# A change to a kernel

A Trainium2 kernel in Tile. Each change is traced through the code before it is run; then its result is given, and at the end why.

## The inputs

From the reference program:

~~~python
D_MODEL = 1024
BATCH = 1
SEQ = 256
DEPTH = 2
HEAD_DIM = 64
NSA_Q_HEADS = 6
NSA_KV_HEADS = 2
NSA_HPG = NSA_Q_HEADS // NSA_KV_HEADS
NSA_WIDTH = NSA_Q_HEADS * HEAD_DIM
N_BRANCH = 3
NSA_KV_COLS = N_BRANCH * 2 * NSA_KV_HEADS * HEAD_DIM
CMP_BLOCK = 32
CMP_STRIDE = 16
CMP_HIDDEN = 64
SEL_BLOCK = 64
SEL_TOP_N = 16
WINDOW = 512
FORCE_SCORE = 1.0e4
GLA_HEADS = 6
GLA_DK = 32
GLA_DV = 64
GLA_WIDTH = GLA_HEADS * GLA_DV
GLA_GATE_RANK = 16
GLA_GATE_NORM = 16.0
GLA_CHUNK = 64
POOL_WINDOWS = (2, 4, 8, 16)
POOL_GROUPS = 4
POOL_GROUP = 64
POOL_WIDTH = POOL_GROUPS * POOL_GROUP
MIX_WIDTH = NSA_WIDTH + GLA_WIDTH + POOL_WIDTH
SPLIT_SIZES = (NSA_WIDTH, NSA_KV_COLS, NSA_Q_HEADS * N_BRANCH,
               GLA_HEADS * GLA_DK, GLA_HEADS * GLA_DK, GLA_WIDTH, GLA_GATE_RANK, GLA_WIDTH,
               POOL_WIDTH)
P_IN = sum(SPLIT_SIZES)
D_FF = 4 * D_MODEL
ROPE_THETA = 500000.0
ROPE_DIM = HEAD_DIM // 4
Q_BLOCK = 128
SEL_Q_BLOCK = 32
LN_EPS = 1e-5
CONV_A = 4
def setup_inputs(seed=0):
    out = dict(first_inputs(seed))
    for name, value in second_inputs(seed + 1).items():
        if name != "x":
            out[name + "_2"] = value
    return out
def setup_inputs(seed=0):
    import zlib
    import numpy as np
    out = dict(_drawn_inputs(seed))
    spreads = {}
    factors = {'gla_b_gate': 8.0,
     'gla_norm_g': 8.0,
     'pool_scale': 8.0,
     'l0_lru_b_a_2': 39.829,
     'l0_lru_b_x_2': 8.0,
     'l0_ffn_conv_b_2': 5.399,
     'l1_ssm_conv_b_2': 7.753,
     'l1_ffn_conv_b_2': 8.0,
     'cmp_pos': 4.088}
    for name, (base, spread) in spreads.items():
        noise = np.random.default_rng([zlib.crc32(name.encode()), seed]).standard_normal(out[name].shape)
        drawn = base * np.exp(spread * noise) if base else spread * noise
        out[name] = __import__('jax').numpy.asarray(drawn.astype(out[name].dtype))
    for name, factor in factors.items():
        out[name] = (out[name] * factor).astype(out[name].dtype)
    return out
~~~

## The kernel

This version passes the check below. Parts that the changes do not touch are left out, as marked.

~~~python
from contextlib import ExitStack
import numpy as np
import concourse.bass as bass
import concourse.tile as tile
from concourse import mybir
F32 = mybir.dt.float32
F32R = mybir.dt.float32r
U32 = mybir.dt.uint32
AF = mybir.ActivationFunctionType
OP = mybir.AluOpType
AX = mybir.AxisListType
PSUM = bass.MemoryType.PSUM
L = 2
D = 1024
T1 = 256
NEG = -1.0e30
ALPHA = float(4.0 ** 0.25)
LN_EPS = 1e-5
WARM = 12
EPS = 1e-6
def _fm_chunks(w, per):
    k, m = w.shape
    n = m // (128 * per)
    a = w.reshape(k // 128, 128, n, per, 128)
    return np.ascontiguousarray(a.transpose(2, 1, 3, 0, 4)).reshape(n, 128, -1)
def _row_chunks(w, nk):
    k, m = w.shape
    a = w.reshape(k // (128 * nk), nk, 128, m)
    return np.ascontiguousarray(a.transpose(0, 2, 1, 3)).reshape(k // (128 * nk), 128, -1)
def _cols(v):
    return np.ascontiguousarray(np.asarray(v).reshape(-1, 128).T)
OFF = np.cumsum([0, 384, 768, 18, 192, 192, 384, 16, 384, 256])
# ... lines 33 to 46 left out
TM, FMC = _w_in_groups()
TMC = [len(g) for g in TM]
# ... lines 49 to 114 left out
def view(ap, off, dims):
    return bass.AP(tensor=ap.tensor, offset=ap.offset + off, ap=[list(ap.ap[0])] + [list(d) for d in dims])
def weights(a):
    def all_(name, piece=1024):
        for i in range(a[name].shape[0]):
            yield name, i, piece
# ... lines 121 to 149 left out
class Kern:
    def __init__(self, ctx, tc, a, vecs, nvec):
        self.ctx, self.tc, self.nc, self.a, self.vecs = ctx, tc, tc.nc, a, vecs
        E = ctx.enter_context
        self.const = E(tc.tile_pool(name="const", bufs=1))
        self.wraw = E(tc.tile_pool(name="wraw", bufs=3))
        self.whl = E(tc.tile_pool(name="whl", bufs=5))
        self.pp = E(tc.tile_pool(name="pp", bufs=1, space=PSUM))
        self.gi = 0
        self.nvec = nvec
        self.epst = {}
        self.order, self.raws = weights(a), []
    def tables(self, name, behind=None):
        with self.tc.issue_after(behind.ins) if behind else ExitStack():
            self.nc.scalar.preload_act_table_set(name)
    def eps(self, v):
        if v not in self.epst:
            t = self.const.tile([128, 1], F32, name=f"c{len(self.epst)}")
            self.nc.vector.memset(t, v)
            self.epst[v] = t
        return self.epst[v]
    def cload(self, name, pool=None, eng=None):
        ap = self.a[name]
        t = (pool or self.const).tile(list(ap.shape), F32, name=name)
        (eng or self.nc.sync).dma_start(t, ap)
        return t
    def v(self, name, k=0, p=128):
        o = self.vecs[name] + k
        return self.vec[0:p, o:o + 1]
    BANKS = {"mm": 2, "a": 2, "b": 1, "c": 1, "d": 2}
    GEMM = ("mm", "mm", "a", "a", "b", "c")
    def bank(self, tag="d"):
        return self.pp.tile([128, 512], F32, tag=tag, bufs=self.BANKS[tag], name=tag)
    def mbank(self):
        return self.bank("mm")
    def gbank(self):
        self.gi += 1
        return self.bank(self.GEMM[self.gi % len(self.GEMM)])
    def wchunk(self, ap, piece=1024):
        key, out = self.ready
        assert key == (ap.tensor.name, ap.offset, piece), (key, ap.tensor.name, ap.offset, piece)
        self.advance()
        return out
    def fetch(self):
        nxt = next(self.order, None)
        if nxt:
            name, i, piece = nxt
            ap = self.a[name][i]
            n = ap.shape[-1]
            raw = self.wraw.tile([128, 2048], F32, tag="raw", name="raw")
            self.dma = self.nc.sync.dma_start(raw[:, :n], ap)
            self.raws.append(((ap.tensor.name, ap.offset, piece), raw, n, piece))
    def advance(self):
        nc = self.nc
        if not self.raws:
            return
        key, raw, n, piece = self.raws.pop(0)
        out = []
        for s in range(0, n, piece):
            h = self.whl.tile([128, 1024], F32R, tag="wh", name="wh")[:, :piece]
            l = self.whl.tile([128, 1024], F32R, tag="wl", name="wl")[:, :piece]
            nc.scalar.activation(h, raw[:, s:s + piece], AF.Copy)
            nc.vector.tensor_tensor(l, raw[:, s:s + piece], h, op=OP.subtract)
            out.append((h, l))
        self.ready = key, out
        self.fetch()
    def warm(self, n, x, behind=None):
        with self.tc.issue_after(behind.ins) if behind else ExitStack():
            d = self.bank()
            for _ in range(n):
                self.nc.tensor.matmul(d[:, 0:128], lhsT=x, rhs=x, start=True, stop=True)
    def mm3(self, out, lh, ll, rh, rl, first, last, **kw):
        mm = self.nc.tensor.matmul
        mm(out, lhsT=lh, rhs=rh, start=first, stop=False, **kw)
        mm(out, lhsT=lh, rhs=rl, start=False, stop=False, **kw)
        self.pe = mm(out, lhsT=ll, rhs=rh, start=False, stop=last, **kw)
    def split(self, xh, xl, x):
        self.nc.scalar.activation(xh, x, AF.Copy)
        self.nc.vector.tensor_tensor(xl, x, xh, op=OP.subtract)
    def layernorm(self, pool, h, g, b, xh, xl, after=None, nd=7):
        nc = self.nc
        V, A = nc.vector, nc.scalar
        nt = lambda name: pool.tile([128, 272], F32, name=name, tag=name, bufs=1)[:, :256]
        z0 = nt("z0")
        csb = pool.tile([128, 272], F32R, name="c", tag="u", bufs=2)[:, :256]
        acc = pool.tile([128, 512], F32, name="acc2", tag="acc2", bufs=1)
        state = {}
        def first(k, y):
            if k == 0:
                V.scalar_tensor_tensor(z0, h[:, 0], ALPHA, y, op0=OP.mult, op1=OP.add)
                cp = self.bank()
                nc.tensor.matmul(cp[:, :256], lhsT=self.ones, rhs=z0, start=True, stop=True)
                A.activation(csb, cp[:, :256], AF.Copy, scale=1.0 / 128)
                V.tensor_tensor(h[:, 0], z0, csb, op=OP.subtract)
            else:
                V.scalar_tensor_tensor(h[:, k], h[:, k], ALPHA, y, op0=OP.mult, op1=OP.add)
        def shift(o):
            nc.tensor.matmul(o, lhsT=self.minus, rhs=csb, start=False, stop=True)
        def add(k, y):
            V.tensor_tensor(h[:, k], y, h[:, k], op=OP.add)
        def stats(k):
            sq = pool.tile([128, 272], F32, name="sq", tag="sq", bufs=3)[:, :256]
# ... lines 252 to 294 left out
    def first_block(self, h, after, late):
        with ExitStack() as c:
            E, tc = c.enter_context, self.tc
            self.c1 = E(tc.tile_pool(name="c1", bufs=1))
            xh, xl = (x[:, :, 0:256] for x in self.X)
            nc = self.nc
            z = self.c1.tile([128, 6, 128], F32, name="azero")
# ... lines 302 to 309 left out
            self.vec = self.c1.tile([128, self.nvec[0]], F32, name="vec1")
            nc.sync.dma_start(self.vec, self.a["vec1"])
            self.k1 = k
            def consts(*names):
                for n in names:
                    k[n] = self.cload(n, self.c1)
            self.minus = self.c1.tile([128, 128], F32R, name="minus")
            nc.scalar.activation(self.minus, self.ident, AF.Copy, scale=-1.0)
            self.consts = [lambda: consts("rope", "rst", "icnt"), lambda: consts("ones64", "nmask", "gmask"), late]
            self.S = self.c1.tile([64, 3, 3, 128], F32, name="S")
            nc.gpsimd.memset(self.S, 0.0)
            self.upad = self.c1.tile([128, 2, 272], F32, name="upad")
            nc.gpsimd.memset(self.upad, 0.0)
            for l in range(L):
                with ExitStack() as c2:
                    self.p1 = c2.enter_context(tc.tile_pool(name="p1", bufs=1))
                    self.w1 = c2.enter_context(tc.tile_pool(name="w1", bufs=2))
                    self.mix1(l, h, xh, xl)
                with ExitStack() as c2:
                    self.p1 = c2.enter_context(tc.tile_pool(name="p1f", bufs=1))
                    self.w1 = c2.enter_context(tc.tile_pool(name="w1f", bufs=2))
                    self.ffn1(l, h, xh, xl, after)
    def mix1(self, l, h, xh, xl):
# ... lines 333 to 335 left out
        V, A = nc.vector, nc.scalar
        sm = p1.tile([128, 64 + 64 + 256 + 192], F32, name="sml", tag="sml", bufs=1)
        (nc.scalar if l else nc.sync).dma_start(sm, a[f"sm{l}"])
        cw1 = p1.tile([128, 2, 16, 64], F32, name="cw1", tag="cw1", bufs=1)
# ... lines 340 to 342 left out
        def stage(i):
            if l == 0:
                with self.tc.issue_after(self.dma.ins):
                    self.consts[i]()
                    if i == 1:
                        cw(nc.sync)
        w2, pos, pw, wg2 = sm[:, 0:64], sm[:, 64:128], sm[:, 128:384], sm[0:16, 384:576]
        def tok(n, evac):
            C = TMC[n]
# ... lines 352 to 368 left out
        def fm(n, evac):
            (wh, wl), = self.wchunk(a[f"winf{l}"][n])
            ps = self.mbank()[:, :256]
            for k in range(8):
                s = slice(k * 128, k * 128 + 128)
                self.mm3(ps, wh[:, s], wl[:, s], xh[:, k], xl[:, k], k == 0, k == 7)
            evac(ps)
        def rope(x):
            tab = k1["rope"]
            ra = w1.tile([128, 2, 6, 16], F32, name="ra", tag="ra", bufs=1)
            rb = w1.tile([128, 2, 6, 16], F32, name="rb", tag="rb", bufs=1)
            cosb = view(tab, 0, [[32, 2], [0, 6], [1, 16]])
            sa = view(tab, 16, [[32, 2], [0, 6], [1, 8]])
            sb = view(tab, 24, [[32, 2], [0, 6], [1, 8]])
            V.tensor_tensor(ra, x[:, :, :, 0:16], cosb, op=OP.mult)
            V.tensor_tensor(rb[:, :, :, 0:8], x[:, :, :, 8:16], sa, op=OP.mult)
            V.tensor_tensor(rb[:, :, :, 8:16], x[:, :, :, 0:8], sb, op=OP.mult)
            V.tensor_tensor(x[:, :, :, 0:16], ra, rb, op=OP.add)
        def to_T(dst, src):
            for j in range(3):
                b = self.bank()
                for t in range(2):
                    tr(b[:, t * 128:t * 128 + 128], src[:, t, 2 * j:2 * j + 2].rearrange("p a b -> p (a b)"))
                A.activation(dst[:, j], b[:, :256], AF.Copy)
        mh = p1.tile([128, 8, 256], F32R, name="mh", tag="mh")
        ml = p1.tile([128, 8, 256], F32R, name="ml", tag="ml")
        qsb = p1.tile([128, 2, 6, 64], F32, name="qsb", tag="tb")
        gsb = p1.tile([128, 2, 34], F32, name="gsb", tag="gsb")
        qT = p1.tile([128, 3, 256], F32, name="qT", tag="qT")
        def ev_q(t, ps):
            A.activation(qsb[:, t].rearrange("p a b -> p (a b)"), ps[:, :384], AF.Copy)
            V.tensor_copy(gsb[:, t], ps[:, 384:418])
        tok(1, ev_q)
        stage(0)
        glT = p1.tile([16, 256], F32, name="glT", tag="glT")
# ... lines 404 to 407 left out
        gq = p1.tile([64, 3, 256], F32, name="gq", tag="gq")
        gk = p1.tile([64, 3, 256], F32, name="gk", tag="gk")
        for p in range(3):
            def ev(ps, p=p):
                A.activation(gq[:, p], ps[0:64], AF.Copy)
                A.activation(gk[:, p], ps[64:128], AF.Copy)
            fm(1 + p, ev)
        stage(1)
        G = self.gla_front(l, gq, gk, glT, wg2)
        rope(qsb)
        to_T(qT, qsb)
        sg = p1.tile([128, 2, 18], F32, name="sg", tag="sg")
# ... lines 420 to 422 left out
        pl = p1.tile([128, 2, 256], F32, name="pl", tag="pl")
        ic = k1["icnt"].rearrange("p (a b) -> p a b", a=2)
        for p in range(2):
            u = up[:, p]
            fm(7 + p, lambda ps, u=u: A.activation(u[:, 16:], ps, AF.Copy))
            s2, s4, s8 = (w1.tile([128, 512], F32, name="P", tag="P", bufs=3) for _ in range(3))
# ... lines 429 to 442 left out
            t = w1.tile([128, 256], F32, name="pm", tag="og")
# ... lines 444 to 446 left out
        ksb = p1.tile([128, 2, 6, 64], F32, name="ksb", tag="gos")
        tok(0, lambda t, ps: A.activation(ksb[:, t].rearrange("p a b -> p (a b)"), ps[:, :384], AF.Copy))
        rope(ksb)
        kT = p1.tile([128, 3, 256], F32, name="kT", tag="kT")
        to_T(kT, ksb)
        vcT = p1.tile([128, 256], F32, name="vcT", tag="vcT")
        fm(0, lambda ps: A.activation(vcT, ps, AF.Copy))
        tb = [p1.tile([128, 16, 2, 15], F32, name=f"tb{j}", tag=f"tb{j}") for j in range(2)]
# ... lines 455 to 466 left out
        hx = w1.tile([128, 30], F32, name="hx", tag="hx")
        hu = w1.tile([128, 30], F32, name="hu", tag="hu")
# ... lines 469 to 482 left out
        kc = p1.tile([128, 15], F32, name="kc", tag="kc")
        vc = p1.tile([15, 128], F32, name="vc", tag="vc")
        A.activation(kc, cb[:, 0:15], AF.Copy)
        A.activation(vc, vb[0:15, 0:128], AF.Copy)
        vsb = p1.tile([128, 2, 256], F32, name="vsb", tag="vsb")
        tok(2, lambda t, ps: A.activation(vsb[:, t], ps[:, :256], AF.Copy))
        gv = p1.tile([128, 2, 384], F32, name="gv", tag="tb")
        tok(3, lambda t, ps: A.activation(gv[:, t], ps[:, :384], AF.Copy))
        gos = p1.tile([128, 3, 256], F32, name="gos", tag="gos")
        self.gla_back(l, G, gv, gos)
        self.nsa(l, qT, kT, kc, vsb, vc, sg, mh, ml)
        big = p1.tile([128, 2048], F32, name="big", tag="cw1")
        gs = big[:, 0:768].rearrange("p (a t) -> p a t", a=3)
        for p in range(3):
            og = w1.tile([128, 256], F32, name="og", tag="og")
# ... lines 498 to 504 left out
        def last(m, o):
            add(m, o)
            stats(m)
# ... lines 508 to 510 left out
    def gemm(self, chunks, nk, per, xh, xl, sink, shift=None, N=256, bank=None):
        pp = max(d for d in range(1, per + 1) if per % d == 0 and d * nk <= 8)
        m = 0
        for c in range(chunks.shape[0]):
            for wh, wl in self.wchunk(chunks[c], pp * nk * 128):
                for i in range(pp):
                    o = (bank or self.mbank)()[:, :N]
                    for k in range(nk):
                        s = slice((i * nk + k) * 128, (i * nk + k) * 128 + 128)
                        self.mm3(o, wh[:, s], wl[:, s], xh[:, k], xl[:, k], k == 0, k == nk - 1 and not (m and shift))
                    if m and shift:
                        shift(o)
                    sink(m, o)
                    m += 1
    def ffn1(self, l, h, xh, xl, after):
        nc, a, p1, w1 = self.nc, self.a, self.p1, self.w1
        V, A = nc.vector, nc.scalar
        hh = p1.tile([128, 32, 256], F32R, name="hh", tag="hh")
        hl = p1.tile([128, 32, 256], F32R, name="hl", tag="hl")
        def relu2(m, o):
            r = w1.tile([128, 256], F32, name="r", tag="r")
            v = w1.tile([128, 256], F32, name="v", tag="v")
            A.activation(r, o, AF.Relu)
            V.tensor_tensor(v, r, r, op=OP.mult)
            self.split(hh[:, m], hl[:, m], v)
# ... lines 536 to 548 left out
        for m in range(8):
            o = self.gbank()[:, :256]
            for half in range(2):
                pcs = self.wchunk(a[f"wdn{l}"][m * 2 + half])
                for j in range(16):
                    k = half * 16 + j
                    wh, wl = pcs[j // 8]
                    s = slice((j % 8) * 128, (j % 8) * 128 + 128)
                    self.mm3(o, wh[:, s], wl[:, s], hh[:, k], hl[:, k], k == 0, k == 31 and not m)
            if m:
                shift(o)
# ... lines 560 to 562 left out
    def sigm_from_neg(self, out, nx):
        A = self.nc.scalar
        A.activation(out, nx, AF.Exp)
        A.activation(out, out, AF.Ln, bias=1.0)
        A.activation(out, out, AF.Exp, scale=-1.0)
    def nsa(self, l, qT, kT, kc, vsb, vc, sg, mh, ml):
# ... lines 569 to 572 left out
        for t in range(2):
            W = 128 * (t + 1)
            q = slice(t * 128, t * 128 + 128)
            P = w1.tile([128, 6, 15], F32, name="pc", tag="pc")
# ... lines 577 to 583 left out
            m = w1.tile([128, 6], F32, name="cm", tag="cm")
# ... lines 585 to 594 left out
            for g in range(2):
# ... lines 596 to 598 left out
                cT = w1.tile([15, 384], F32, name="cT", tag="cT", bufs=1)
# ... lines 600 to 602 left out
            for h in range(3):
                for g in range(2):
# ... lines 605 to 607 left out
                    P = w1.tile([128, 512], F32, name="P", tag="P", bufs=3)
                    m = w1.tile([128, 2], F32, name="m2", tag="m2", bufs=4)
                    sm = w1.tile([128, 2], F32, name="s2", tag="s2", bufs=4)
# ... lines 611 to 625 left out
                    PT = w1.tile([128, 512], F32, name="PT", tag="PT", bufs=2)
# ... lines 627 to 634 left out
    def gla_front(self, l, gq, gk, glT, wg2):
        nc, p1, w1, k1 = self.nc, self.p1, self.w1, self.k1
        mm, V, A = nc.tensor.matmul, nc.vector, nc.scalar
        x = p1.tile([64, 3, 256], F32, name="gx", tag="ta")
        y = p1.tile([64, 3, 256], F32, name="gy", tag="gy")
        e = p1.tile([64, 3, 256], F32, name="ge", tag="ge")
        kt = p1.tile([128, 2, 192], F32, name="gkt", tag="gkt")
        dc = p1.tile([64, 3, 4], F32, name="dc", tag="dc")
# ... lines 643 to 669 left out
    def gla_back(self, l, G, gv, gos):
# ... lines 671 to 673 left out
        S = self.S
# ... lines 675 to 689 left out
        for t in range(2):
# ... lines 691 to 712 left out
            sq = w1.tile([128, 3, 128], F32, name="gsq", tag="gsq", bufs=1)
# ... lines 714 to 722 left out
NF = 22
SLOPES = [float(2.0 ** (-8.0 * (i + 1) / 16)) for i in range(16)]
def prep2(i, add, vec):
# ... lines 726 to 772 left out
    vec("dtb", np.tile(g("l1_dt_bias"), 4)[:, None])
    vec("alog", np.tile(g("l1_a_log"), 4)[:, None])
# ... lines 775 to 799 left out
class Kern2(Kern):
    def run(self, out):
        nc, a, tc = self.nc, self.a, self.tc
        E = self.ctx.enter_context
        st = E(tc.tile_pool(name="st", bufs=1))
        self.nrm = E(tc.tile_pool(name="nrm", bufs=1))
        h = st.tile([128, 8, T2], F32, name="h")
        self.X = [st.tile([128, 8, T2], F32R, name=n) for n in ("xh", "xl")]
# ... lines 808 to 816 left out
        v2 = st.tile([128, self.nvec[1]], F32, name="vec2")
        def late():
            nc.sync.dma_start(h[:, :, 0:16], a["metaT"].rearrange("p (k t) -> p k t", k=8))
            nc.sync.dma_start(v2, a["vec2"])
        w = self.vecs["mix_pre_norm0"]
        after, done = self.prenorm(h, lambda k: v2[:, w + k:w + k + 1], 0)
        self.first_block(x, after, late)
        self.vec = v2
        self.yn = E(tc.tile_pool(name="p2", bufs=1)).tile([128, 8, T2], F32, name="yn")
        wv = lambda name: lambda k: self.v(name, k)
        for l in range(2):
# ... lines 828 to 830 left out
            with ExitStack() as c2:
                self.p1 = c2.enter_context(tc.tile_pool(name=f"mx{l}", bufs=1))
                self.w1 = c2.enter_context(tc.tile_pool(name=f"mw{l}", bufs=2))
# ... lines 834 to 839 left out
            with ExitStack() as c2:
                self.p1 = c2.enter_context(tc.tile_pool(name=f"ff{l}", bufs=1))
                self.w1 = c2.enter_context(tc.tile_pool(name=f"fw{l}", bufs=2))
# ... lines 843 to 848 left out
    def rms_rstd(self, sqs, n, N, warm=False):
        nc = self.nc
        st = self.bank()[:, :N]
        for i, s in enumerate(sqs):
            last = nc.tensor.matmul(st, lhsT=self.ones, rhs=s, start=i == 0, stop=i == len(sqs) - 1)
        if warm:
            self.warm(WARM, self.ones, last)
        rs = self.nrm.tile([128, T2], F32, name="rs", tag="rs", bufs=1)[:, :N]
        nc.scalar.activation(rs, st, AF.Ln, scale=1.0 / n, bias=self.eps(EPS))
        self.last = nc.scalar.activation(rs, rs, AF.Exp, scale=-0.5)
        return rs
    def sumsq(self, state, k, x, N):
        nc = self.nc
        sq = self.nrm.tile([128, T2], F32, name="sq", tag="sq", bufs=3)[:, :N]
        nc.scalar.activation(sq, x, AF.Square)
        if k == 0:
            state["a"] = sq
        elif k < 7:
            acc = state["a"] if k > 1 else self.nrm.tile([128, T2], F32, name="acc", tag="acc", bufs=1)[:, :N]
            nc.vector.tensor_tensor(acc, state["a"], sq, op=OP.add)
            state["a"] = acc
        else:
            state["s"] = [state["a"], sq]
    def prenorm(self, h, w, lo):
        nc = self.nc
        N = T2 - lo
        state = {}
        def after(k):
            x = h[:, k, lo:]
            nc.scalar.activation(self.X[0][:, k, lo:], x, AF.Copy, scale=w(k))
            nc.vector.scalar_tensor_tensor(self.X[1][:, k, lo:], x, w(k), self.X[0][:, k, lo:], op0=OP.mult, op1=OP.subtract)
            self.sumsq(state, k, x, N)
        return after, lambda: self.rms_rstd(state["s"], D, N)
    def normalized(self, h, w, rs, lo, z, ks=range(8)):
        N = T2 - lo
        for k in ks:
            u = self.nrm.tile([128, T2], F32, name="u", tag="u", bufs=2)[:, :N]
            self.nc.vector.scalar_tensor_tensor(u, h[:, k, lo:], self.v(w, k), rs, op0=OP.mult, op1=OP.mult)
            self.split(z[0][:, k, lo:], z[1][:, k, lo:], u)
    def scaled(self, o, rs):
        N = o.shape[-1]
        t = self.w1.tile([128, T2], F32, name="so", tag="so", bufs=2)[:, :N]
        self.nc.vector.tensor_tensor(t, o, rs, op=OP.mult)
        return t
    def postnorm(self, h, w, lo):
        nc = self.nc
        N = T2 - lo
        y = self.yn
        state = {}
        def feed(k, ps, first=True, last=True):
            if first:
                if last:
                    self.sumsq(state, k, ps, N)
                nc.scalar.activation(y[:, k, :N], ps, AF.Copy, scale=self.v(w, k) if last else 1.0)
            else:
                state["w"] = True
                nc.vector.tensor_tensor(y[:, k, :N], ps, y[:, k, :N], op=OP.add)
                self.sumsq(state, k, y[:, k, :N], N)
        def finish(after):
            rs = self.rms_rstd(state["s"], D, N, True)
            for k in range(8):
                if "w" in state:
                    nc.vector.scalar_tensor_tensor(y[:, k, :N], y[:, k, :N], self.v(w, k), rs, op0=OP.mult, op1=OP.mult)
                else:
                    nc.vector.tensor_tensor(y[:, k, :N], y[:, k, :N], rs, op=OP.mult)
                nc.vector.tensor_tensor(h[:, k, lo:], h[:, k, lo:], y[:, k, :N], op=OP.add)
                after(k)
        return feed, finish
    def gemm_k(self, chunks, M, x, banks):
        nk = 8 // chunks.shape[0]
        for k in range(8):
            if k % nk == 0:
                pcs = self.wchunk(chunks[k // nk], 1024 if M == 512 else M)
            per = pcs[0][0].shape[-1] // M
            wh, wl = pcs[(k % nk) // per]
            for m, ps in enumerate(banks):
                s = slice((k % per) * M + m * 128, (k % per) * M + m * 128 + 128)
                self.mm3(ps, wh[:, s], wl[:, s], x[0][:, k], x[1][:, k], k == 0, k == 7)
    def ffn2(self, l, h, rs, lo, lo2, feed):
        nc, a, p1, w1 = self.nc, self.a, self.p1, self.w1
        V, A = nc.vector, nc.scalar
        N, N2 = T2 - lo, T2 - lo2
        sh = N - N2
        X = [x[:, :, lo:] for x in self.X]
        z = [p1.tile([128, 8, T2], F32R, name=f"fz{i}") for i in range(2)]
        Z = [x[:, :, lo:] for x in z]
        self.tables("gelu_apprx_tanh_and_others", self.last)
        hh = p1.tile([128, NF, T2], F32R, name="hh2", tag="hh2")
        hl = p1.tile([128, NF, T2], F32R, name="hl2", tag="hl2")
        def conv(o, t):
            y = w1.tile([128, T2], F32, name="cv", tag="cv", bufs=4)[:, :N2]
            A.activation(y, o[:, sh:], AF.Identity, scale=self.v(f"fcw2{l}", t), bias=self.v(f"fcb{l}", t))
            for j in (1, 2):
                z = max(0, j - sh)
                if j == 1:
                    y1 = w1.tile([128, T2], F32, name="cv1", tag="cv1", bufs=2)[:, :N]
# ... lines 945 to 950 left out
        def gated(j, og, ou):
            g = conv(og, j)
            u = conv(ou, NF + j)
            self.last = A.activation(g, g, AF.Gelu_apprx_tanh)
            V.tensor_tensor(u, g, u, op=OP.mult)
            self.split(hh[:, j, :N2], hl[:, j, :N2], u)
# ... lines 957 to 960 left out
        NU = 13
        for j in range(2, NF):
# ... lines 963 to 966 left out
            for wh, wl in self.wchunk(a[f"fupb{l}"][j - 2]):
                o.append(self.gbank()[:, :N])
                for k in range(8):
                    s = slice(k * 128, k * 128 + 128)
# ... lines 971 to 975 left out
        for m in range(8):
            o = self.gbank()[:, :N2]
            A_ = [(p, list(range(i * 8, i * 8 + 8))) for i, p in enumerate(self.wchunk(a[f"fdna{l}"][m]))] if m % 2 == 0 else []
            if m % 2 == 0:
                bp = self.wchunk(a[f"fdnb{l}"][m // 2], 768)
            B_ = [(bp[m % 2], list(range(16, 22)))]
            if m % 2:
                A_ = [(p, list(range(i * 8, i * 8 + 8))) for i, p in enumerate(self.wchunk(a[f"fdna{l}"][m]))]
# ... lines 984 to 991 left out
    def gemm8(self, chunks, xh, xl, N, sink, bank=None):
        m = 0
        for c in range(chunks.shape[0]):
            for wh, wl in self.wchunk(chunks[c]):
                o = (bank or self.mbank)()[:, :N]
                for k in range(8):
                    s = slice(k * 128, k * 128 + 128)
                    self.mm3(o, wh[:, s], wl[:, s], xh[:, k], xl[:, k], k == 0, k == 7)
                sink(m, o)
                m += 1
    def conv4(self, y, o, pre, t):
        self.nc.scalar.activation(y, o, AF.Identity, scale=self.v(f"{pre}cw3", t), bias=self.v(f"{pre}cb", t))
        for j in (1, 2, 3):
            self.nc.vector.scalar_tensor_tensor(y[:, j:], o[:, :T2 - j], self.v(f"{pre}cw{3 - j}", t), y[:, j:],
                                                op0=OP.mult, op1=OP.add)
    def softplus(self, x, tmp):
        nc = self.nc
        V, A = nc.vector, nc.scalar
        e, w, ln = (tmp[:, i] for i in range(3))
        A.activation(e, x, AF.Abs)
        A.activation(e, e, AF.Exp, scale=-1.0)
        V.tensor_scalar(w, e, 1.0, None, op0=OP.add)
        last = A.activation(ln, w, AF.Ln)
        V.scalar_tensor_tensor(w, w, -1.0, e, op0=OP.add, op1=OP.subtract)
        V.tensor_tensor(ln, ln, w, op=OP.subtract)
        V.scalar_tensor_tensor(x, x, 0.0, ln, op0=OP.max, op1=OP.add)
        return last
    def griffin(self, h, rs, feed):
        nc, a, p1, w1 = self.nc, self.a, self.p1, self.w1
        V, A, mm = nc.vector, nc.scalar, nc.tensor.matmul
        X = self.X
        Z = [p1.tile([128, 8, T2], F32R, name=f"az{i}") for i in range(2)]
# ... lines 1024 to 1026 left out
        gt = p1.tile([128, 8, T2], F32, name="lgt")
        xc = p1.tile([128, 8, T2], F32, name="lxc", tag="lxc")
        tr = p1.tile([128, 8, T2], F32, name="ltr", tag="ltr")
        tt = p1.tile([128, 8, T2], F32, name="ltt")
# ... lines 1031 to 1038 left out
        sp = p1.tile([128, 8], F32, name="lsp")
        o = self.vecs["lam"]
        V.tensor_scalar(sp, self.vec[:, o:o + 8], -1.0, None, op0=OP.mult)
        last = self.softplus(sp, p1.tile([128, 4, 8], F32, name="lst"))
        V.tensor_scalar(sp, sp, -4.0, None, op0=OP.mult)
        hb_ = p1.tile([128, 16], F32, name="lhb")
        o = self.vecs["lba"]
        V.tensor_scalar(hb_, self.vec[:, o:o + 16], 0.5, None, op0=OP.mult)
        ns = p1.tile([128, 18], F32, name="lns")
# ... lines 1048 to 1053 left out
        def lru_gates(k):
            ti = w1.tile([128, T2], F32, name="lti", tag="ll1", bufs=3)
            for j, dst in ((0, tr[:, k]), (1, ti)):
                g = self.bank()[:, :T2]
                w = lw[:, (k * 2 + j) * 128:(k * 2 + j) * 128 + 128]
                mm(g, lhsT=w, rhs=xc[:, k], start=True, stop=True)
                A.activation(dst, g, AF.Tanh, scale=0.5, bias=hb_[:, j * 8 + k:j * 8 + k + 1])
            V.scalar_tensor_tensor(xc[:, k], ti, 1.0, xc[:, k], op0=OP.add, op1=OP.mult)
            return A.activation(tt[:, k], tr[:, k], AF.Tanh, scale=sp[:, k:k + 1], bias=sp[:, k:k + 1])
        def lru(k):
            l1 = w1.tile([128, T2], F32, name="ll1", tag="ll1", bufs=3)
            A.activation(l1, tt[:, k], AF.Ln, scale=-1.0, bias=1.0)
            A.activation(tt[:, k], tt[:, k], AF.Ln, scale=-0.5, bias=self.eps(1e-37))
            V.tensor_tensor(l1, tt[:, k], l1, op=OP.subtract)
            A.activation(l1, l1, AF.Exp, scale=0.5)
            V.tensor_tensor(l1, l1, xc[:, k], op=OP.mult)
            A.activation(tr[:, k], tr[:, k], AF.Exp, scale=sp[:, k:k + 1], bias=sp[:, k:k + 1])
            V.tensor_tensor_scan(l1, tr[:, k], l1, 0.0, op0=OP.mult, op1=OP.add)
            V.tensor_tensor(l1, l1, gt[:, k], op=OP.mult)
            self.split(X[0][:, k], X[1][:, k], l1)
        def ev_x(m, o):
            self.conv4(xc[:, m], o, "l", m)
            self.last = lru_gates(m)
        self.gemm8(a["ain"][2:6], *Z, T2, ev_x, self.gbank)
        kT = p1.tile([128, T2], F32, name="akT")
        vT = p1.tile([128, T2], F32, name="avT")
        qT = p1.tile([128, 8, T2], F32, name="aqT")
        vA = p1.tile([128, 2, 128], F32, name="avA")
        vM = p1.tile([16, 128], F32, name="avM")
# ... lines 1083 to 1097 left out
        for c in range(5):
            self.gemm8(a["ain"][6 + c:7 + c], *Z, T2, lambda m, o: ev_qkv(2 * c + m, o), self.gbank if c < 3 else None)
            with self.tc.issue_after(self.last.ins):
                if c == 1:
                    self.tables("natural_log_exp_and_others")
                for k in range(2 * c - 2, 2 * c) if c else ():
                    lru(k)
        yb = [p1.tile([128, 8, T2], F32R, name=f"yb{i}", tag=t) for i, t in enumerate(("lxc", "ltr"))]
        qM = p1.tile([128, 8, 16], F32, name="aqM")
        V.tensor_copy(qM, qT[:, :, 0:16])
        def softmax(P, m, hs, nsk, scales):
            n = P.shape[1]
            V.tensor_tensor(m[:, 0, :n], m[:, 0, :n], hs, op=OP.mult)
            V.tensor_tensor(m[:, 0, :n], m[:, 0, :n], nsk, op=OP.min)
            V.tensor_tensor(m[:, 1, :n], m[:, 0, :n], nsk, op=OP.subtract)
            A.activation(m[:, 1, :n], m[:, 1, :n], AF.Exp)
            for i in range(n):
                A.activation(P[:, i], P[:, i], AF.Exp, scale=scales[i], bias=m[:, 0, i:i + 1],
                             accum_out=m[:, 2, i:i + 1])
            V.tensor_tensor(m[:, 2, :n], m[:, 2, :n], m[:, 1, :n], op=OP.add)
            V.reciprocal(m[:, 2, :n], m[:, 2, :n])
        def scores(P, sc, b, m):
            V.tensor_tensor_reduce(P, sc, b, scale=-0.125, scalar=3.0e38, op0=OP.add, op1=OP.min, accum_out=m)
        def attend(blk, kv, hb):
            W = 272 if blk else 144
            k0 = 0 if blk else 128
            q0 = 16 + 128 * blk
            bt = bias[:, 144:416] if blk else bias[:, 0:144]
            kp = slice(kv * 64, kv * 64 + 64)
            P = w1.tile([128, 4, T2], F32, name="aP", tag="aP")[:, :, :W]
            m = w1.tile([128, 3, 4], F32, name="am", tag="am")
            h0 = kv * 8 + hb * 4
            for i in range(4):
                sc = self.bank("a")
                mm(sc[:, :W], lhsT=qT[kp, hb * 4 + i, q0:q0 + 128], rhs=kT[kp, k0:272], start=True, stop=True)
                scores(P[:, i], sc[:, :W], bt, m[:, 0, i:i + 1])
            softmax(P, m, slope[:, h0:h0 + 4], ns[:, h0:h0 + 4], [-s for s in SLOPES[h0:h0 + 4]])
            nb = 2 if blk else 1
            for i in range(4):
                V.tensor_scalar(P[:, i], P[:, i], m[:, 2, i:i + 1], None, op0=OP.mult)
            PT = w1.tile([128, 4, 2, 128], F32, name="aPT", tag="aPT", bufs=1)
            PM = w1.tile([16, 512], F32, name="aPM", tag="aPM")
            pm = self.bank()
            for i in range(4):
                nc.tensor.transpose(pm[0:16, i * 128:i * 128 + 128], P[:, i, 128 * nb:128 * nb + 16], self.ident)
            A.activation(PM, pm[0:16], AF.Copy)
            per = 2 if blk else 4
            for i0 in range(0, 4, per):
                pt = self.bank("b")
                for i in range(per):
                    for j in range(nb):
                        c = (i * nb + j) * 128
                        nc.tensor.transpose(pt[:, c:c + 128], P[:, i0 + i, j * 128:j * 128 + 128], self.ident)
                A.activation(PT[:, i0:i0 + per, 0:nb],
                             pt.rearrange("p (a b c) -> p a b c", a=per, b=nb), AF.Copy)
            o = self.bank("c")
            mm(o[kp], lhsT=vM[:, kp], rhs=PM, start=True, stop=False, skip_group_check=True)
            for i in range(4):
                for j in range(nb):
                    vv = vA[:, (1 - j) if blk else 0, kp]
                    mm(o[kp, i * 128:i * 128 + 128], lhsT=vv, rhs=PT[:, i, j], start=False, stop=j == nb - 1,
                       skip_group_check=True)
            ov = o[kp].rearrange("p (a t) -> p a t", a=4)
            s = slice(hb * 4, hb * 4 + 4)
            self.split(yb[0][kp, s, q0:q0 + 128], yb[1][kp, s, q0:q0 + 128], ov)
        def attend_meta(kv):
            kp = slice(kv * 64, kv * 64 + 64)
            sc = self.bank("a")
            mm(sc[:, 0:16], lhsT=qM[kp].rearrange("p a b -> p (a b)"), rhs=kT[kp, 256:272], start=True, stop=True)
            P = w1.tile([128, 1, 16], F32, name="aPq", tag="aPq")
            m = w1.tile([128, 3, 4], F32, name="am", tag="am")
            scores(P[:, 0], sc[:, 0:16], bias[:, 416:432], m[:, 0, 0:1])
            softmax(P, m, slope[:, 16 + kv:17 + kv], ns[:, 16 + kv:17 + kv], [slope[:, 26 + kv:27 + kv]])
            V.tensor_scalar(P[:, 0], P[:, 0], m[:, 2, 0:1], None, op0=OP.mult)
            pt = self.bank("b")
            nc.tensor.transpose(pt[0:16, 0:128], P[:, 0], self.ident)
            PM = w1.tile([16, 512], F32, name="aPM", tag="aPM")
            A.activation(PM[:, 0:128], pt[0:16, 0:128], AF.Copy)
            o = self.bank("c")
            mm(o[kp, 0:128], lhsT=vM[:, kp], rhs=PM[:, 0:128], start=True, stop=True)
            ov = o[kp, 0:128].rearrange("p (a t) -> p a t", a=8)
            self.split(yb[0][kp, :, 0:16], yb[1][kp, :, 0:16], ov)
        with self.tc.issue_after(self.last.ins):
            for hb in range(2):
                for blk in (1, 0):
                    for kv in range(2):
                        attend(blk, kv, hb)
            for kv in range(2):
                attend_meta(kv)
        self.gemm8(a["aouta"], *X, T2, lambda m, o: feed(m, o, True, False))
        self.gemm8(a["aoutb"], *yb, T2, lambda m, o: feed(m, o, False, True))
    def mamba(self, h, rs, feed):
        nc, a, p1, w1 = self.nc, self.a, self.p1, self.w1
        V, A, mm, tr = nc.vector, nc.scalar, nc.tensor.matmul, nc.tensor.transpose
        X = self.X
        Z = [p1.tile([128, 8, T2], F32R, name=f"sz{i}") for i in range(2)]
        lo = 14
        cut = lambda z: [x[:, :, lo:] for x in z]
        dram = self.ctx.enter_context(self.tc.tile_pool(name="scr", bufs=1, space=bass.MemoryType.DRAM))
        tri = self.cload("stri", p1)
        rst = self.cload("srst", p1)
        mh = [X, Z]
        g0 = [self.bank(t)[:, :T2] for t in ("b", "a", "a", "c", "mm")]
        self.gemm_k(a["bina"], 640, X, g0)
        na = p1.tile([128, 1], F32, name="sna")
        A.activation(na, self.v("alog"), AF.Exp)
        V.tensor_scalar(na, na, -1.0, None, op0=OP.mult)
        dt = p1.tile([128, T2], F32, name="sdt")
        V.tensor_tensor(dt, g0[0], rs, op=OP.mult)
        A.activation(dt, dt, AF.Identity, bias=self.v("dtb"))
        self.last = self.softplus(dt, w1.tile([128, 4, T2], F32, name="sst_", tag="scsb"))
        da = p1.tile([128, T2], F32, name="sda")
        cs = p1.tile([128, T2], F32, name="scs")
        V.tensor_scalar(da, dt, na, None, op0=OP.mult)
        V.tensor_tensor_scan(cs, rst, da, 0.0, op0=OP.mult, op1=OP.add)
        csd = dram.tile([32, T2], F32, name="csd")
        nc.sync.dma_start(csd, cs[0:32])
        lc = p1.tile([32, 2], F32, name="slc")
        V.tensor_copy(lc, view(cs[0:32], 15, [[128, 2]]))
        lcd = dram.tile([32, 2], F32, name="lcd")
        nc.sync.dma_start(lcd, lc)
        V.tensor_copy(cs[32:64], dt[32:64])
        cT = p1.tile([128, 2, 64], F32, name="scT")
        c0 = p1.tile([16, 64], F32, name="sc0")
        b = self.bank("b")
        for c in range(2):
            tr(b[:, c * 64:c * 64 + 64], cs[0:64, 16 + 128 * c:144 + 128 * c], self.ident[0:64, 0:64])
        tr(b[0:16, 128:192], cs[0:64, 0:16], self.ident[0:64, 0:64])
        A.activation(cT.rearrange("p a b -> p (a b)"), b[:, 0:128], AF.Copy)
        A.activation(c0, b[0:16, 128:192], AF.Copy)
        bc = lambda h, n, p, inner: bass.AP(tensor=csd.tensor, offset=csd.offset + h * T2, ap=[[0, p]] + inner)
        last = p1.tile([128, 32, 2], F32, name="slast")
        nc.sync.dma_start(last.rearrange("p a b -> p (a b)"), bass.AP(tensor=lcd.tensor, offset=lcd.offset, ap=[[0, 128], [1, 64]]))
        w0 = p1.tile([16, 32], F32, name="sw0")
        wc = p1.tile([128, 32], F32, name="swc")
        dec = p1.tile([128, 32], F32, name="sdec")
        V.tensor_tensor(w0, last[0:16, :, 0], c0[:, 0:32], op=OP.subtract)
        V.tensor_tensor(wc, last[:, :, 1], cT[:, 0, 0:32], op=OP.subtract)
        def conv_silu(dst, o, t):
            y = w1.tile([128, T2], F32, name="scv", tag="scv", bufs=3)
            self.conv4(y, o, "s", t)
            silu(dst, y)
        def silu(dst, x):
            with self.tc.issue_after(self.last.ins):
                self.silus.append(A.activation(dst, x, AF.Silu))
        ssqs = [p1.tile([128, 4, T2], F32, name=f"sssq{i}") for i in range(2)]
        yall = [self.yn, p1.tile([128, 8, T2], F32, name="syb")]
        def mdbank():
            self.gi += 1
            return self.bank("mm" if self.gi % 2 else "d")
        def ends():
            A.activation(w0, w0, AF.Exp)
            A.activation(wc, wc, AF.Exp)
            A.activation(dec, last[:, :, 1], AF.Exp)
            V.tensor_tensor(w0, w0, c0[:, 32:64], op=OP.mult)
            V.tensor_tensor(wc, wc, cT[:, 0, 32:64], op=OP.mult)
        def decays(g):
            csb = w1.tile([128, 4, T2], F32, name="scsb", tag="scsb")
            nc.sync.dma_start(csb, bc(4 * g, 4, 128, [[1, 4 * T2]]))
            e2 = w1.tile([128, 2, T2], F32, name="se2", tag="se2")
            for e in range(2):
                nc.sync.dma_start(e2[e * 64:e * 64 + 64], bc(4 * g + e, 2, 64, [[2 * T2, 2], [1, T2]]))
            with self.tc.issue_after(self.last.ins if g == 1 else self.silus[-1].ins):
                if g != 1:
                    self.tables("natural_log_exp_and_others")
                if g == 5:
                    rstd(0)
                if g == 0:
                    ends()
                A.activation(e2, e2, AF.Exp)
                W = w1.tile([128, 2, 4, 128], F32, name="sW", tag="sW")
                W0 = w1.tile([16, 4, 16], F32, name="sW0", tag="sW0")
                for c in range(2):
                    for i in range(4):
                        A.activation(W[:, c, i], csb[:, i, 16 + 128 * c:144 + 128 * c], AF.Relu, scale=-1.0,
                                     bias=cT[:, c, 4 * g + i:4 * g + i + 1])
                V.tensor_tensor(W0, csb[0:16, :, 0:16], view(c0, 4 * g, [[1, 4], [0, 16]]), op=OP.subtract)
                V.tensor_scalar(W0, W0, 0.0, None, op0=OP.min)
                A.activation(W, W, AF.Exp, scale=-1.0)
                self.last = A.activation(W0, W0, AF.Exp)
            if g:
                self.tables("silu_and_others", self.last)
            self.decay.append((W, W0, e2))
        NORM = range(4, 12)
        def group(g):
            u = X if g < 2 else Z
            yb = yall[g // 4][:, (g % 4) * 2:(g % 4) * 2 + 2]
            B = w1.tile([128, T2], F32, name="sB", tag="sB")
            C = w1.tile([128, T2], F32, name="sC", tag="sC")
            x = w1.tile([128, 2, T2], F32, name="sx", tag="sx")
            zz = w1.tile([128, 2, T2], F32, name="szz", tag="szz")
            def sink(m, o):
                if g < 2:
                    o = self.scaled(o, rs[:, T2 - o.shape[-1]:])
                if m == 0:
                    conv_silu(B, o, 16 + g)
                elif m == 1:
                    conv_silu(C, o, 24 + g)
                elif m < 4:
                    conv_silu(x[:, m - 2], o, 2 * g + m - 2)
                else:
                    silu(zz[:, m - 4, lo:], o)
                if g * 6 + m in NORM:
                    self.normalized(h, "mix_pre_norm1", rs, 0, Z, (NORM.index(g * 6 + m),))
                if m in STEPS and g:
                    step()
            if g > 1:
                decays(g)
            if g:
                self.gemm8(a["bin"][3 * g - 2:3 * g], *u, T2, sink, mdbank)
                self.gemm8(a["bin"][3 * g:3 * g + 1], *cut(u), T2 - lo, lambda m, o: sink(4 + m, o), mdbank)
            else:
                for m in range(4):
                    sink(m, g0[m + 1])
                self.gemm8(a["bin"][0:1], *cut(u), T2 - lo, lambda m, o: sink(4 + m, o), mdbank)
                decays(0)
                decays(1)
            self.ssd = ssd(g, B, C, x, zz, yb, *self.decay.pop(0))
        STEPS = (0, 1, 2, 3, 5)
        def step():
            with self.tc.issue_after(self.pe.ins):
                next(self.ssd, None)
        def ssd(g, B, C, x, zz, yb, W, W0, e2):
            cb = self.bank("b")
            for c in range(2):
                s = slice(16 + 128 * c, 144 + 128 * c)
                mm(cb[:, c * 128:c * 128 + 128], lhsT=B[:, s], rhs=C[:, s], start=True, stop=True)
            mm(cb[0:16, 256:272], lhsT=B[:, 0:16], rhs=C[:, 0:16], start=True, stop=True)
            cm = w1.tile([128, 272], F32, name="scm", tag="scm", bufs=1)
            V.tensor_tensor(cm[:, 0:256].rearrange("p (c l) -> p c l", c=2), cb[:, 0:256].rearrange("p (c l) -> p c l", c=2),
                            view(tri, 0, [[0, 2], [1, 128]]), op=OP.mult)
            V.tensor_tensor(cm[0:16, 256:272], cb[0:16, 256:272], tri[0:16, 0:16], op=OP.mult)
            V.tensor_tensor(W, W, view(cm, 0, [[128, 2], [0, 4], [1, 128]]), op=OP.mult)
            V.tensor_tensor(W0, W0, view(cm[0:16], 256, [[0, 4], [1, 16]]), op=OP.mult)
            yield
            xt = self.bank("a")
            for c in range(2):
                for j in range(2):
                    tr(xt[:, c * 256 + j * 128:c * 256 + j * 128 + 128], x[:, j, 16 + 128 * c:144 + 128 * c], self.ident)
            xd = w1.tile([128, 2, 4, 64], F32, name="sxd", tag="sxd")
            xw = w1.tile([128, 4, 64], F32, name="sxw", tag="sxw")
            x4 = xt.rearrange("p (c h d) -> p c h d", c=2, h=4)
            V.tensor_tensor(xd, x4, view(cT, 32 + 4 * g, [[64, 2], [1, 4], [0, 64]]), op=OP.mult)
            V.tensor_tensor(xw, x4[:, 0], view(wc, 4 * g, [[1, 4], [0, 64]]), op=OP.mult)
            xt0 = self.bank("a")
            for j in range(2):
                tr(xt0[0:16, j * 128:j * 128 + 128], x[:, j, 0:16], self.ident)
            tr(xt0[0:16, 256:384], B[:, 0:16], self.ident)
            tr(xt0[:, 384:512], B[:, 16:144], self.ident)
            xd0 = w1.tile([16, 4, 64], F32, name="sxd0", tag="sxd0", bufs=1)
            xw0 = w1.tile([16, 4, 64], F32, name="sxw0", tag="sxw0", bufs=1)
            x04 = xt0[0:16, 0:256].rearrange("p (h d) -> p h d", h=4)
            V.tensor_tensor(xd0, x04, view(c0, 32 + 4 * g, [[1, 4], [0, 64]]), op=OP.mult)
            V.tensor_tensor(xw0, x04, view(w0, 4 * g, [[1, 4], [0, 64]]), op=OP.mult)
            bt = w1.tile([128, 256], F32, name="sbt", tag="sbt", bufs=1)
            A.activation(bt[0:16, 0:128], xt0[0:16, 256:384], AF.Copy)
            A.activation(bt[:, 128:256], xt0[:, 384:512], AF.Copy)
            yield
            st = self.bank("c")
            pv = w1.tile([128, 2, 4, 64], F32, name="spv", tag="spv")
            mm(st[:, 0:256], lhsT=bt[0:16, 0:128], rhs=xw0.rearrange("p h d -> p (h d)"), start=True, stop=True)
            mm(st[:, 256:512], lhsT=bt[:, 128:256], rhs=xw.rearrange("p h d -> p (h d)"), start=True, stop=True)
            s4 = st.rearrange("p (c h d) -> p c h d", c=2, h=4)
            A.activation(pv[:, 0], s4[:, 0], AF.Copy)
            V.tensor_tensor(pv[:, 1], pv[:, 0], view(dec, 4 * g, [[1, 4], [0, 64]]), op=OP.mult)
            V.tensor_tensor(pv[:, 1], pv[:, 1], s4[:, 1], op=OP.add)
            yield
            yo = self.bank("a")
            for q in range(2):
                for c in range(2):
                    mm(yo[:, q * 256 + c * 128:q * 256 + c * 128 + 128],
                       lhsT=pv[:, c, 2 * q:2 * q + 2].rearrange("p h d -> p (h d)"),
                       rhs=C[:, 16 + 128 * c:144 + 128 * c], start=True, stop=True)
            yd = self.bank("a")
            for q in range(2):
                for c in range(2):
                    for e in range(2):
                        mm(yd[e * 64:e * 64 + 64, q * 256 + c * 128:q * 256 + c * 128 + 128],
                           lhsT=xd[:, c, 2 * q + e], rhs=W[:, c, 2 * q + e], start=True, stop=True)
            y0 = self.bank("c")
            for q in range(2):
                for e in range(2):
                    mm(y0[e * 64:e * 64 + 64, q * 16:q * 16 + 16], lhsT=xd0[:, 2 * q + e], rhs=W0[:, 2 * q + e],
                       start=True, stop=True)
            A.activation(yb[:, :, 0:16], y0[:, 0:32].rearrange("p (q l) -> p q l", q=2), AF.Copy)
            v2 = lambda t: t.rearrange("p (q l) -> p q l", q=2)
            V.tensor_tensor(yb[:, :, 16:], v2(yo), e2[:, :, 16:], op=OP.mult)
            V.tensor_tensor(yb[:, :, 16:], yb[:, :, 16:], v2(yd), op=OP.add)
            for j in range(2):
                V.scalar_tensor_tensor(yb[:, j, lo:], x[:, j, lo:], self.v("dsk", 2 * g + j), yb[:, j, lo:],
                                       op0=OP.mult, op1=OP.add)
            V.tensor_tensor(yb[:, :, lo:], yb[:, :, lo:], zz[:, :, lo:], op=OP.mult)
            sq = [self.nrm.tile([128, T2], F32, name="sq", tag="sq", bufs=3) for _ in range(2)]
            for j in range(2):
                A.activation(sq[j][:, lo:], yb[:, j, lo:], AF.Square)
            yield
            ss = self.bank("b")[:, lo:T2]
            for j in range(2):
                mm(ss, lhsT=self.ones, rhs=sq[j][:, lo:], start=j == 0, stop=j == 1)
            A.activation(ssqs[g // 4][:, g % 4, lo:], ss, AF.Copy)
        def rstd(half):
            ssq = ssqs[half][:, :, lo:]
            A.activation(ssq, ssq, AF.Ln, scale=1.0 / 256, bias=self.eps(EPS))
            A.activation(ssq, ssq, AF.Exp, scale=-0.5)
        def normed(half, k):
            y = yall[half][:, k, lo:]
            V.scalar_tensor_tensor(y, y, self.v("gnorm", half * 8 + k), ssqs[half][:, k // 2, lo:], op0=OP.mult, op1=OP.mult)
            self.split(*(x[:, k, lo:] for x in mh[half]), y)
        def outa(m, o):
            feed(m, o, True, False)
            if m < 5:
                step()
            if m == 4:
                self.tables("natural_log_exp_and_others", self.silus[-1])
                rstd(1)
                for k in range(8):
                    normed(1, k)
        self.silus, self.decay = [], []
        self.tables("silu_and_others", self.last)
        for g in range(8):
            group(g)
            if g > 4:
                for k in ((0, 1), (2, 3, 4), (5, 6, 7))[g - 5]:
                    normed(0, k)
        self.gemm8(a["bouta"], *cut(mh[0]), T2 - lo, outa)
        self.gemm8(a["boutb"], *cut(mh[1]), T2 - lo, lambda m, o: feed(m, o, False, True))
def _pack(i):
    arrays, vecs, nvec = {}, {}, []
    def add(name, v):
        arrays[name] = np.ascontiguousarray(v, dtype=np.float32)
    for prep, consts, name in ((prep1, consts1, "vec1"), (prep2, consts2, "vec2")):
        parts, n = [], [0]
        def vec(name, v):
            vecs[name] = n[0]
            parts.append(np.asarray(v))
            n[0] += v.shape[1]
        prep(i, add, vec)
        consts(add)
        add(name, np.concatenate(parts, 1))
        nvec.append(n[0])
    return arrays, vecs, nvec
def body(ctx, tc, a, vecs, nvec, out):
    nc = tc.nc
    Kern2(ctx, tc, a, vecs, nvec).run(out)
def kernel(**inputs):
    import concourse.bacc as bacc
    from concourse.bass_utils import run_bass_kernel_spmd
    inputs = {k: np.asarray(v) for k, v in inputs.items()}
    arrays, vecs, nvec = _pack(inputs)
    nc = bacc.Bacc("TRN2", target_bir_lowering=False, num_devices=1)
    a = {k: nc.dram_tensor(k, v.shape, F32, kind="ExternalInput").ap() for k, v in arrays.items()}
    out = nc.dram_tensor("out", (8, 128, T1), F32, kind="ExternalOutput").ap()
    with tile.TileContext(nc) as tc, ExitStack() as ctx:
        body(ctx, tc, a, vecs, nvec, out)
    r = run_bass_kernel_spmd(nc, [arrays], core_ids=[0])
    o = r.results[0]["out"]
    return np.ascontiguousarray(o.transpose(2, 0, 1)).reshape(1, T1, D)
~~~

## The check

Each version is built for the chip and then run in the instruction-level simulator with its race detector on. The run must end, and the outputs must be finite and agree with the reference within bounds. A version can fail by a data race, a semaphore race, a deadlock, NaN or inf, wrong values, a read of memory that it has not written, or a refusal by the build. The simulator fills memory that was never written with NaN and refuses most reads of bytes that still belong to an earlier tile. Tile gives a tile its slot at its first write; tiles of one tag take their slots in the order in which the code first writes them, while other ready work may be reordered; a deadlock over slots is found when the kernel is built. The race detector takes semaphore waits and drains, with what follows from them, as order. Queue order serves between TensorE's matmuls and transposes, except in the row-tile case below; on another engine it does not order a compute instruction's write after an earlier compute instruction's read, whatever the distance. It also counts as data races, when nothing orders them, two engines on one PSUM bank and 32-partition quadrant, reads included; two matmuls from different row tiles of one tiling mode into one bank and quadrant; and two Pool instructions in which different Q7 cores both read or both write the same 16 partitions, the cores being counted from each operand's start partition. A wait on an engine's compute instruction covers its earlier compute instructions. Most reads of SBUF or PSUM bytes last written under another tensor's name are refused, padding included.

## Change 1, to the kernel above

~~~diff
--- before.py
+++ after.py
@@ -1299,8 +1299,7 @@
                     silu(zz[:, m - 4, lo:], o)
                 if g * 6 + m in NORM:
                     self.normalized(h, "mix_pre_norm1", rs, 0, Z, (NORM.index(g * 6 + m),))
-                if m in STEPS and g:
-                    step()
+                step(6 * g + m)
             if g > 1:
                 decays(g)
             if g:
@@ -1312,11 +1311,15 @@
                 self.gemm8(a["bin"][0:1], *cut(u), T2 - lo, lambda m, o: sink(4 + m, o), mdbank)
                 decays(0)
                 decays(1)
-            self.ssd = ssd(g, B, C, x, zz, yb, *self.decay.pop(0))
-        STEPS = (0, 1, 2, 3, 5)
-        def step():
+            stages = ssd(g, B, C, x, zz, yb, *self.decay.pop(0))
+            for n in STEPS:
+                slots.setdefault(6 * g + 6 + n, []).append(stages)
+        STEPS = (0, 1, 3, 4, 6)
+        slots = {}
+        def step(n):
             with self.tc.issue_after(self.pe.ins):
-                next(self.ssd, None)
+                for stages in slots.get(n, ()):
+                    next(stages, None)
         def ssd(g, B, C, x, zz, yb, W, W0, e2):
             cb = self.bank("b")
             for c in range(2):
@@ -1405,9 +1408,8 @@
             self.split(*(x[:, k, lo:] for x in mh[half]), y)
         def outa(m, o):
             feed(m, o, True, False)
-            if m < 5:
-                step()
-            if m == 4:
+            step(48 + m)
+            if m == STEPS[-1]:
                 self.tables("natural_log_exp_and_others", self.silus[-1])
                 rstd(1)
                 for k in range(8):
~~~

### Trace

1. The diff, hunk by hunk.
- Hunk 1, `sink`: the guarded `step()` becomes `step(6 * g + m)` on every m, including g = 0.
- Hunk 2, `group` and `step`: `self.ssd` gives way to the dict `slots`; generator g is entered under keys `6*g+6+n` for n in `STEPS = (0, 1, 3, 4, 6)`. This touches the trace position of the ssd stages S3 to S5; the five stages use PSUM tags "a", "b", "c", w1 tags scm, sxd, sxw, sxd0, sxw0, sbt, spv, nrm tag "sq", and `ssqs`.
- Hunk 3, `outa`: `step(48 + m)` on every m; the table load, `rstd(1)` and `normed(1, k)` move from m == 4 to m == 6.

2. Schedule. `ssd` has four `yield`s, so five `next` calls run all of it. Sink (g, m) carries index 6g+m.
- Before: S1 to S5 of group g ran at m = 0, 1, 2, 3, 5 of group g+1.
- After: S1 at (g+1, 0), S2 at (g+1, 1), S3 at (g+1, 3), S4 at (g+1, 4), S5 at (g+2, 0).
- g = 0: keys 6, 7, 9, 10, 12. g = 3: keys 24, 25, 27, 28, 30. g = 6: keys 42, 43, 45, 46, 48. g = 7: keys 48, 49, 51, 52, 54.
- Are the keys registered in time? Group g registers at its end, its lowest key 6g+6 is first called in group g+1. Sinks of group 0 call keys 0 to 5, which are empty. They do read `self.pe`, which `gemm_k` has already set through `mm3`.
- Does `outa` reach key 54? `feed(m, ...)` indexes `y[:, k]` of 8 chunks, so m runs 0 to 7 and keys 48 to 55 are called. Every generator gets five calls.
- In key 6g+12 the list holds generator g first, appended by group g, then generator g+1. S5(g) is traced before S1(g+1).

3. Readers of `ssqs`. S5 writes `ssqs[g // 4][:, g % 4, lo:]`.
- `rstd(0)` runs in `decays(5)`, called at the start of group 5 by `if g > 1: decays(g)`, before any sink of group 5.
- `rstd(0)` reads and writes `ssqs[0][:, :, lo:]`, all four slices, in place.
- Slice 3 comes from S5 of group 3, key 6·3+12 = 30, which is sink (5, 0). That sink is traced inside `gemm8`, after `decays(5)`.
- Before the change S5(3) ran at (4, 5), ahead of `decays(5)`.
- So `A.activation(ssq, ssq, AF.Ln, ...)` now precedes the write of slice 3 in the trace. Dependencies follow the trace: the later copy is ordered after the Ln and Exp as a write after read and write.
- Does another line write slice 3 first? `ssqs[0]` is a tile named `sssq0` in `p1`; its only printed writers are S5 and `rstd`. No memset covers it. Slices 0, 1, 2 are written at keys 12, 18, 24, so the tile has its slot, and slice 3 (272·4 = 1088 bytes per partition at offset 3264, read from column 14) has no writer under that name.
- What do those bytes hold? `p1` is pool `mx1`, opened after `first_block` pools, `mx0` and `ff0` were closed. `ffn1` alone held hh and hl at 32 KiB each per partition, `ffn2` held two tiles of 22·272·4 bytes plus `fz`, and `griffin` held many tiles of 8704 bytes. `sssq0` follows `sz0`, `sz1` (17408 bytes) and small tiles. The address is the allocator's choice, but those bytes very likely belonged to an earlier tile. Such a read is refused. On fresh bytes the read is still of unwritten memory.
- Finding: `rstd(0)` reads unwritten bytes on every schedule.

4. What follows if the read were let through. S5(3) then overwrites slice 3 with the raw sum of squares. `normed(0, 6)` and `normed(0, 7)` use `ssqs[0][:, k // 2]` = slice 3 after group 7 and would multiply by the sum, not its inverse root. This gives wrong values, later than step 3.

5. `rstd(1)` at m == 6 of `outa`. `step(54)` runs S5(7) just above the `if`, so slices 0 to 3 of `ssqs[1]` (keys 36, 42, 48, 54) are written first. `normed(1, k)` writes Z, read by the `boutb` gemm afterwards. This half is closed by the order of those two lines.

6. A build failure would come before step 3, so the slots need counting. Tag "sq" has `bufs=3` and is shared with `sumsq`.
- In groups: the pair of S4(g), written at (g+1, 4), is read at (g+2, 0). The next pair is written at (g+2, 4). At most two are live. `normalized` uses tag "u".
- In `outa`: `feed(m, o, True, False)` has first true and last false, so it skips `sumsq`. The S4(6) pair (key 46) is read at key 48; the S4(7) pair (key 52) is read at key 54. `sumsq` starts in `boutb`, after both.
- No allocation waits on a reader traced later.

7. PSUM tags.
- "b" has one slot. Key 6g+12 takes `ss`, copies it out, then takes `cb` for S1(g+1), which waits for that copy. Both tiles are written and read inside their stage.
- "a" has two slots: `xt`, `xt0` in S2, `yo`, `yd` in S4, all consumed within the stage. At group 0 the banks `g0[1]` to `g0[4]` are consumed by sinks 0 to 3 before key 6.
- "c": `st` in S3 and `y0` in S4, each read out in its own stage.
- The gemms use "mm" and "d" only, so no cycle forms.

8. w1 tags with two slots.
- sW, sW0, se2: `decays(g+2)` needs the slot of group g, last read by S4(g) at (g+1, 4), traced earlier.
- sB, sC, sx, szz of group g+2 are first written from (g+2, 0). Group g's last readers are S2 and S4 in group g+1; S5 reads only `sq`.
- S4(g) reads `zz` of group g, complete since (g, 5).
- Single-slot sxd0, sxw0, sbt of S2(g+1) follow S3(g) and S4(g) in the trace.
- `issue_after(self.pe.ins)` points to an already traced matmul, so its edges run backwards only.

9. `yn` in `outa`. `feed` overwrites `yn[:, m]`, which is `yall[0]`; all `normed(0, k)` are traced before. Groups 6 and 7 write `yall[1]`. `normed(0, 0..1)` after group 5 read `yb` of group 0, long written. No instruction or tile is added, so space is unchanged.

10. Weighing. The build should succeed, since steps 6 to 8 close every slot question and Tile orders the moved accesses. The first fault, certain on every schedule, is the Ln in `rstd(0)` reading slice 3 of `sssq0` before S5(3) writes it. The forecast is a refused read of unwritten or stale bytes. The wrong scale of step 4 lies behind it.

Verdict before the run: it reads memory that it has not written, or goes out of bounds (chance of passing: 2 in 100).

### Result

The version read memory that it had not written, or went out of bounds.

~~~text
RuntimeError: Attempt to read data for sbuf tensor sssq0_12807 (id: 1513) accessed memory that's potentially conflicting with
  - hh2_10060 (line 936, 
~~~

## Trying a fix

Step 3 found it: sssq0_12807 (id 1513) is `ssqs[0]`; the conflicting hh2_10060 (line 936, then the message is cut) is the closed `ffn2` tile `hh2`. `rstd(0)` must follow sink (5, 0), so it moves to `decays(6)`; `normed(0, k)` must follow it, leaving the five stages' schedule untouched.

~~~diff
--- before.py
+++ after.py
@@ -1261,5 +1261,5 @@
                 if g != 1:
                     self.tables("natural_log_exp_and_others")
-                if g == 5:
+                if g == 6:
                     rstd(0)
                 if g == 0:
@@ -1419,6 +1419,6 @@
         for g in range(8):
             group(g)
-            if g > 4:
-                for k in ((0, 1), (2, 3, 4), (5, 6, 7))[g - 5]:
+            if g > 5:
+                for k in range(4 * g - 24, 4 * g - 20):
                     normed(0, k)
         self.gemm8(a["bouta"], *cut(mh[0]), T2 - lo, outa)
~~~

Keys 12, 18, 24 and 30 all come before `decays(6)`, so all four slices are written before the Ln. Chunks 0 to 3 are then normalized after group 6 and 4 to 7 after group 7, each once, before `bouta` reads X and `feed` overwrites `yn`. No tile is added. The remaining risk is a slot deadlock or race in the moved stages that the early refusal hid; the trace's slot counts make that unlikely. Chance of passing: 88 in 100.

The patched version passed the check.

The run confirms that every slice of `ssqs[0]` is now written before `rstd(0)` reads it and that the outputs agree; the patched version was not run on a chip. The patch cures the order. It gives up the `normed(0, 0)` and `normed(0, 1)` calls after group 5: the eight chunks now fall after groups 6 and 7 only. The two hunks were tested together, so neither is proven alone.

## Why change 1 failed

The rule comes from the check's statement: most reads of bytes last written under another tensor's name are refused. In the code, a stage must be traced before its reader.

Before the change, the fifth stage of group 3 ran at sink (4, 5), ahead of `decays(5)`; that position alone protected `rstd(0)`.

A chip would be harmed (not run): the late copy overwrites slice 3 with the raw sum of squares, which `normed(0, 6)` and `normed(0, 7)` then use as their scale. The patched version lacks this second fault.

The trace in hindsight. Step 3 decided it: key 30 falls after `decays(5)`. Its guess that the bytes belonged to an earlier tile is settled by the message, so no NaN fill arose.

Step 7 says "The gemms use "mm" and "d" only"; `gemm_k` writes `g0`, on tags "b", "a", "a", "c", "mm". It is traced before every `ssd` stage, so no cycle follows, and the build succeeded.

Step 2's "Before" line holds for groups 0 to 6 only; the five stages of group 7 were at m = 0 to 4 of `outa`. Step 2 took m up to 7 from `y[:, k]`; the shape of `a["bouta"]` is left out. Step 3 took `T2` as 272, whose definition is not printed. Step 4 stays not run.

To carry over. When a change moves a stage of a deferred generator later in the trace, list every reader of that stage's output, including those called at the head of the next group such as `rstd(0)` in `decays(5)`, and compare trace positions slice by slice.
